# A change to a kernel

A Trainium2 kernel in raw Bass. Each change is traced through the code before it is run; then its result is given, and at the end why.

## The inputs

From the reference program:

~~~python
D_MODEL = 1024
BATCH = 1
SEQ = 1024
DEPTH = 1
DEC_BATCH = 1
DEC_SEQ = 64
PAST_LEN = 512
CHUNK = 64
QBLOCK = 128
EPS = 1e-6
MLA_HEADS = 8
Q_LORA = 256
KV_LORA = 128
NOPE_DIM = 64
ROPE_DIM = 32
V_DIM = 64
QK_DIM = NOPE_DIM + ROPE_DIM
ATT_WIDTH = MLA_HEADS * V_DIM
ROPE_BASE = 10000.0
GM_HEADS = 8
GM_HEAD_DIM = 64
GM_WIDTH = GM_HEADS * GM_HEAD_DIM
GM_CHUNK = 128
MIX_WIDTH = ATT_WIDTH + GM_WIDTH
IN_COLS = Q_LORA + KV_LORA + ROPE_DIM + 2 * GM_WIDTH
N_GROUPS = 4
EXPERTS_PER_GROUP = 8
N_EXPERTS = N_GROUPS * EXPERTS_PER_GROUP
TOP_K = 2
D_EXPERT = 256
MOE_BLOCK = 128
kernel_name = "hymba_mla_gmlp_hmoe_stream_step"
_drawn_inputs = setup_inputs
def setup_inputs(seed: int = 0) -> dict:
    key = jax.random.key(seed)
    ks = iter(jax.random.split(key, 40))
    def nrm(shape, scale):
        return jax.random.normal(next(ks), shape, jnp.float32) * scale
    def gain(shape):
        return 1.0 + nrm(shape, 0.02)
    L, D = DEPTH, D_MODEL
    return {
        "x_prompt": nrm((BATCH, SEQ, D), 1.0),
        "x_sample": nrm((DEC_BATCH, DEC_SEQ, D), 1.0),
        "cache_ckv": nrm((L, DEC_BATCH, PAST_LEN, KV_LORA), 1.0),
        "cache_krope": nrm((L, DEC_BATCH, PAST_LEN, ROPE_DIM), 1.0),
        "c_prompt": nrm((BATCH, D), 1.0),
        "c_sample": nrm((DEC_BATCH, D), 1.0),
        "w_ada": nrm((L, D, 6 * D), 0.3 * D ** -0.5),
        "b_ada": nrm((L, 6 * D), 0.01),
        "g_norm_mix": gain((L, D)),
        "w_in": nrm((L, D, IN_COLS), D ** -0.5),
        "g_q_lat": gain((L, Q_LORA)),
        "w_uq": nrm((L, Q_LORA, MLA_HEADS * QK_DIM), Q_LORA ** -0.5),
        "g_kv_lat": gain((L, KV_LORA)),
        "w_ukv": nrm((L, KV_LORA, MLA_HEADS * (NOPE_DIM + V_DIM)), KV_LORA ** -0.5),
        "g_qnorm": gain((L, QK_DIM)),
        "g_knorm": gain((L, QK_DIM)),
        "g_ln_v": gain((L, GM_WIDTH)),
        "b_ln_v": nrm((L, GM_WIDTH), 0.02),
        "w_spatial": nrm((L, GM_HEADS, GM_CHUNK, GM_CHUNK), GM_CHUNK ** -0.5),
        "b_spatial": gain((L, GM_HEADS, GM_CHUNK)),
        "g_out_attn": gain((L, ATT_WIDTH)),
        "g_out_gmlp": gain((L, GM_WIDTH)),
        "w_out": nrm((L, MIX_WIDTH, D), MIX_WIDTH ** -0.5),
        "g_norm_ffn": gain((L, D)),
        "w_router_group": nrm((L, D, N_GROUPS), D ** -0.5),
        "b_router_group": nrm((L, N_GROUPS), 0.01),
        "w_router_expert": nrm((L, D, N_EXPERTS), D ** -0.5),
        "b_router_expert": nrm((L, N_EXPERTS), 0.01),
        "w_gate_e": nrm((L, N_EXPERTS, D, D_EXPERT), D ** -0.5),
        "w_up_e": nrm((L, N_EXPERTS, D, D_EXPERT), D ** -0.5),
        "w_down_e": nrm((L, N_EXPERTS, D_EXPERT, D), D_EXPERT ** -0.5),
    }
def setup_inputs(seed=0):
    import zlib
    import numpy as np
    out = dict(_drawn_inputs(seed))
    spreads = {}
    factors = {'b_ada': 3.529,
     'g_q_lat': 8.0,
     'g_kv_lat': 7.297,
     'g_qnorm': 8.0,
     'g_knorm': 8.0,
     'g_ln_v': 2.8,
     'b_ln_v': 2.97,
     'b_spatial': 8.0,
     'g_out_attn': 8.0,
     'g_out_gmlp': 8.0,
     'g_norm_ffn': 8.0,
     'b_router_group': 8.0,
     'b_router_expert': 8.0}
    for name, (base, spread) in spreads.items():
        noise = np.random.default_rng([zlib.crc32(name.encode()), seed]).standard_normal(out[name].shape)
        drawn = base * np.exp(spread * noise) if base else spread * noise
        out[name] = __import__('jax').numpy.asarray(drawn.astype(out[name].dtype))
    for name, factor in factors.items():
        out[name] = (out[name] * factor).astype(out[name].dtype)
    return out
~~~

## The kernel

This version passes the check below. Parts that the changes do not touch are left out, as marked.

~~~python
from contextlib import ExitStack
import numpy as np
import concourse.bass as bass
from concourse import mybir
F32 = mybir.dt.float32
BF16 = mybir.dt.bfloat16
I32 = mybir.dt.int32
U32 = mybir.dt.uint32
ALU = mybir.AluOpType
ACT = mybir.ActivationFunctionType
AXX = mybir.AxisListType.X
P = 128
D = 1024
KD = D // P
NT = 8
SEQ = NT * P
DEC = 64
TOK = SEQ + DEC
PAST = 512
NC_ = PAST // P
H = 8
QL, KVL, RD, ND, VD = 256, 128, 32, 64, 64
QK = ND + RD
LAT = QL + KVL + RD
GW = 512
EPS = 1e-6
NG, EG = 4, 8
NE = NG * EG
DE = 256
MAXOV = (2 * TOK) // P - 1
NB = NE + MAXOV
YROWS = NB * P
ZROWS = MAXOV * P // NT
assert ZROWS * NT == MAXOV * P and ZROWS % P == 0
ADA_COLS = 256
ADA_CHUNKS = 6 * D // ADA_COLS
NEG = -1e30
ROWS = [P] * NT + [DEC]
# ... lines 39 to 44 stand in the diff
class Serial:
    def __init__(self, eng, step):
        self.eng, self.step = eng, step
        self.off = 0
    def __call__(self, ins, signal=None):
        s = signal or self.step
        s.n += 1
        ins.then_inc(s.sem, 1)
        self.eng.wait_ge(s.sem, s.n + (self.off if s is self.step else 0))
class Banks:
    def __init__(self, tiles, filled, freed, order):
        self.tiles, self.filled, self.freed = tiles, filled, freed
        self.at, total, uses = {}, [0] * len(tiles), [0] * len(tiles)
        for n, (tag, readers) in enumerate(order):
            b = n % len(tiles)
            assert tag not in self.at, tag
            self.at[tag] = (b, uses[b], total[b])
            uses[b] += 1
            total[b] += readers
        self.total = total
    def claim(self, pe, tag):
        b, _, before = self.at[tag]
# ... lines 67 to 93 left out
def build_in(nc, a, o, ctx):
    def sem(name):
        return nc.alloc_semaphore(name)
    cursor = [(nc.sbuf_base + 63) // 64 * 64]
    def sb(name, shape, dt=F32):
        n = int(np.prod(shape[1:])) * (2 if dt == BF16 else 4)
        t = nc.alloc_sbuf_tensor_at(name, list(shape), dt, offset=cursor[0])
        cursor[0] += (n + 31) // 32 * 32
        assert cursor[0] <= nc.sbuf_usable_end, (name, cursor[0])
        return t
# ... lines 104 to 109 left out
    q_d = nc.dram_tensor("q_scratch", (TOK, H * QK), F32).ap()
    k_d = nc.dram_tensor("k_scratch", (KEYROWS, H * QK), F32).ap()
# ... lines 112 to 118 left out
    ident = sb("ident", [P, P])
# ... lines 120 to 138 left out
    W_uq = sb("W_uq", [P, 2, H * QK])
    W_ukv = sb("W_ukv", [P, H * (ND + VD)])
# ... lines 141 to 154 left out
    qh = sb("qh", [P, H, QK])
    kh = sb("kh", [P, 2, H, QK])
    vh = sb("vh", [P, 2, H, VD])
    gm = sb("gm", [P, GW])
    junk = sb("junk", [P, D])
    ada_acc = sb("ada_acc", [P, 2, ADA_COLS])
    zeros = sb("zeros", [P, D // 2])
    cn = sb("cn", [P, NC_, P])
    latT_c = sb("latT_c", [P, NC_, P])
    sq_q = sb("sq_q", [P, H, QK])
    sq_k = sb("sq_k", [P, H, ND])
    rot = sb("rot", [P, H, RD])
    rot2 = sb("rot2", [P, H, RD])
    krot = sb("krot", [P, RD])
    ctmp = sb("ctmp", [P, RD])
    wsp = sb("wsp", [P, H, P])
    wspT = sb("wspT", [P, H, P])
    ln_g = sb("ln_g", [P, GW])
    ln_b = sb("ln_b", [P, GW])
    rope_q = sb("rope_q", [P, NT, 2 * RD])
    rope_k = sb("rope_k", [P, NT, 2 * RD])
    grope = sb("grope", [P, 2, 2 * RD])
# ... lines 177 to 183 stand in the diff
    x_att = sb("x_att", [P, 2, D])
    prob = sb("prob", [P, 2, SEQ])
    probT = sb("probT", [P, 2, NT, P])
    mT = sb("mT", [P, KD, P])
    attn = sb("attn", [P, GW])
    h2 = sb("h2", [P, D])
    h2T = sb("h2T", [P, KD, P])
    gate_a = sb("gate_a", [P, D])
    A2 = sb("A2", [P, D])
    B2 = sb("B2", [P, D])
    assert cursor[0] <= nc.sbuf_usable_end
    cursor[0] = stage_base
    tmp2 = sb("tmp2", [P, D])
    junk2 = sb("junk2", [P, D])
# ... lines 198 to 212 stand in the diff
    WG = sb("WG", [P, SLOTS, KD, DE])
    WU = sb("WU", [P, SLOTS, KD, DE])
    WD = sb("WD", [P, SLOTS, 2, D])
    xg = sb("xg", [P, 2, D])
    xT = sb("xT", [P, KD, P])
    sg = sb("sg", [P, DE])
    hid = sb("hid", [P, DE])
    hidT = sb("hidT", [P, 2, P])
    yb = sb("yb", [P, 2, D])
    gi = sb("gi", [P, 2], I32)
    YBUF = 3
    y1b = sb("y1b", [P, YBUF, D])
    y2b = sb("y2b", [P, YBUF, D])
    gate_m = sb("gate_m", [P, 2, D])
    route_base = cursor[0]
    x2_all = sb("x2_all", [P, NT + 1, D])
    cursor[0] = route_base
    E1 = sb("E1", [P, NT + 1, NE])
    E2 = sb("E2", [P, NT + 1, NE])
    E = sb("E", [P, NT + 1, NE])
    big = sb("big", [P, NT + 1, NE])
    big2 = sb("big2", [P, NT + 1, NE])
    base = sb("base", [P, NT + 1, NE])
    rt = sb("rt", [P, 24, NT + 1, EG])
    cnt = sb("cnt", [P, 8, NE])
    cmp_ = sb("cmp", [P, NE, MAXOV])
    onehot = sb("onehot", [P, 2, NT + 1, P])
    bhot = sb("bhot", [P, 2, NT + 1, 2, NB])
    thr = sb("thr", [P, MAXOV])
    ovf = sb("ovf", [P, MAXOV + 1])
    posf = sb("posf", [P, 2, NT + 1])
    ri = sb("ri", [P, 2, NT + 1], I32)
    bi = sb("bi", [P, 2, NT + 1], I32)
    rf = sb("rf", [P, 2, NT + 1])
    bf = sb("bf", [P, 2, NT + 1])
    s_params = sem("params_loaded")
    s_c = sem("c_loaded")
    s_ada = [sem(f"ada_chunk_loaded{i}") for i in range(3)]
    s_cache = sem("cache_loaded")
    s_wkv = sem("w_ukv_loaded")
    s_wlat = sem("w_in_lat_loaded")
    s_wgu = sem("w_in_gate_loaded")
    s_wgv = sem("w_in_value_loaded")
    s_wuq = sem("w_uq_loaded")
    s_wout = sem("w_out_loaded")
# ... lines 258 to 264 stand in the diff
    s_cT = sem("cache_transposed")
    s_fold1 = sem("gains_folded")
    s_wsp = sem("spatial_weights_ready")
    s_lss = sem("latent_square_sums_ready")
    s_rx = sem("router_exponents_ready")
    s_ry = sem("router_exponentials_ready")
    s_A1 = sem("mix_scale_ready")
    s_aused = [sem(f"ada_chunk_used{i}") for i in range(3)]
    s_modT = sem("ada_columns_ready")
    s_rope = sem("rotary_tables_loaded")
    s_ss = sem("x_square_sum_ready")
    s_xn = sem("x_normed")
    s_hTa = sem("hT_by_act")
    s_hTv = sem("hT_by_dve")
    s_lat = sem("latents_copied")
    s_latn = sem("latents_normed")
    s_latT = sem("latents_transposed")
    s_sqk = sem("k_squares_and_v_ready")
    s_u = sem("u_ready")
    s_gv = sem("gelu_v_ready")
    s_vr = sem("v_rows_ready")
# ... lines 286 to 289 left out
    s_out1 = {k: sem(f"stored_{k}") for k in ("lat0", "lat1", "k0", "k1", "v0", "v1", "q", "gm", "vs")}
# ... lines 291 to 294 left out
    s_rs = sem("reciprocal_roots_ready")
    act_step, dve_step, pool_step = (Signal(sem(f"{n}_step")) for n in ("act", "dve", "pool"))
# ... lines 297 to 321 left out
        order1 += [(("q0", t), 2), (("q1", t), 2)]
    order1 += [(("ada", j), 1) for j in END_ADA[:2]] + kv_use(NT) + [(("mix", NT), 1)]
    order1 += [(("ada", j), 1) for j in END_ADA[2:]] + [(("adaT", END_ADA[0]), 1)]
    b1 = Banks(psum, f1, e1, order1)
    s_ld2 = {k: [sem(f"{k}_reloaded{i}") for i in range(4 if k == "k" else 2)] for k in ("q", "k", "gm", "x")}
    s_vl = [sem(f"v_reloaded{i}") for i in range(2)]
    s_wr = sem("router_weights_loaded")
    s_qkT = sem("q_and_k_transposed")
    s_keys = sem("key_tile_consumed")
    s_S = [sem(f"scores_ready{i}") for i in range(2)]
    s_nmax = sem("row_max_ready")
    s_prob = sem("probabilities_ready")
    s_PT = sem("probabilities_transposed")
    s_Ofree = sem("attention_copied")
    s_mrg = sem("merged_ready")
    s_mT = sem("merged_transposed")
    s_y = sem("out_projection_done")
    s_x2 = sem("residual_ready")
    s_x2sq = sem("residual_square_sum_ready")
    s_yfree = sem("out_projection_read")
    s_h2 = sem("ffn_input_ready")
# ... lines 343 to 348 stand in the diff
    s_end2 = sem("attended")
    seq = [SAMPLE] + list(range(NT))
    key_tiles = {SAMPLE: [9 + c for c in range(NC_)] + [SAMPLE]} | {t: [t] for t in range(NT)}
    def slot0(t):
        return NT - NC_ - 1 if t == SAMPLE else 0
    def kslot(t, kt):
        return t if t < NT else slot0(t) + (kt - 9 if kt >= 9 else NC_)
    def nkeys(t):
        return PAST + DEC if t == SAMPLE else P * (t + 1)
    def blocks(t):
        n = nkeys(t)
        return [(b, min(P, n - P * b)) for b in range((n + P - 1) // P)]
    OUT_PARTS = [(0, 0, 3), (0, 3, 6), (0, 6, KD), (1, 0, 2), (1, 2, 4), (1, 4, 6), (1, 6, KD)]
    sums = lambda s: 16 if s % 2 == 0 else 64
    LAST = len(seq) - 1
    def beside(s, h):
        work = []
        if s == 0 and h in (2, 3):
            work += [("vectors", h - 2, 0)]
        if s >= 2 and h < 3:
            work += [("W_out", s - 2, 4 + h)]
# ... lines 370 to 377 left out
        if s < LAST and h == 5:
            work += [("prep", s + 1, 0)]
        return work
    closing = [("W_out", LAST - 1, i) for i in range(4, 7)] + [("mT", LAST, 0)] + [("W_out", LAST, i) for i in range(3)] + [("h2T", LAST - 1, 0)]
    closing += [("W_out", LAST, i) for i in range(3, 7)] + [("router", LAST - 1, 0), ("h2T", LAST, 0), ("router", LAST, 0)]
    def uses(work, s, _):
        t = seq[s]
        if work == "prep":
            return [((f"kT{half}", kt), 1) for kt in key_tiles[t] for half in range(2)] + [((f"qT{half}", t), 1) for half in range(2)]
# ... lines 387 to 392 left out
    for s, t in enumerate(seq):
# ... lines 394 to 432 left out
    prompt_or_sample = lambda t: 1 if t == SAMPLE else 0
    def bcast(ap, shape):
        return ap.broadcast_to(list(shape))
# ... lines 436 to 440 left out
    def store_tail(sp, s):
        t = seq[s]
        R = ROWS[t]
# ... lines 444 to 448 left out
    def _(sp):
# ... lines 450 to 461 left out
        sp.dma_start(cck[:, :, KVL:KVL + RD], w["cache_krope"][0, 0].rearrange("(c p) n -> p c n", p=P)).then_inc(s_cache, 16)
# ... lines 463 to 473 left out
        def store_kv(kt):
            R = P if kt != SAMPLE else DEC
# ... lines 476 to 481 left out
        def store_gm(t):
            R = ROWS[t]
            if t == SAMPLE:
# ... lines 485 to 488 left out
        for t in range(NT + 1):
# ... lines 490 to 496 left out
            if t < NT:
# ... lines 498 to 502 left out
                sp.dma_start(yb_d[z:z + ZROWS].rearrange("(p j) (a n) -> p (j a) n", p=P, a=2),
                             zeros[:].unsqueeze(1).broadcast_to([P, 2 * ZROWS // P, D // 2])).then_inc(s_zst, 16)
# ... lines 505 to 519 left out
        for k, m in (("lat0", 2 * (NT // 2 + 1)), ("lat1", 2 * (NT // 2)), ("k0", (NT + 2 + NC_) // 2), ("k1", (NT + 1 + NC_) // 2), ("v0", (NT + 2 + NC_) // 2), ("v1", (NT + 1 + NC_) // 2), ("q", NT + 1), ("gm", NT + 1), ("vs", 1)):
            sp.wait_ge(s_out1[k], 16 * m)
        sp.wait_ge(s_zst, 16 * NT)
        sp.sem_inc(s_end1, 1)
        sp.wait_ge(s_end1, 4)
        nk = 0
        def new_keys(s):
            nonlocal nk
            t = seq[s]
            for i, kt in enumerate(key_tiles[t]):
                r = P if kt != SAMPLE else DEC
# ... lines 531 to 537 left out
            if s >= 2:
                sp.wait_ge(s_heads, s - 1)
            for kt in key_tiles[t]:
                r = P if kt != SAMPLE else DEC
# ... lines 542 to 545 left out
        sp.dma_start(b_r[:, 0:NG], bcast(w["b_router_group"], [P, NG])).then_inc(s_wr, 16)
        sp.dma_start(b_r[:, NG:], bcast(w["b_router_expert"], [P, NE])).then_inc(s_wr, 16)
        for s, t in enumerate(seq):
            R = ROWS[t]
            if s < LAST:
# ... lines 551 to 558 left out
        store_tail(sp, LAST - 1)
        store_tail(sp, LAST)
        for i in range(2):
            sp.wait_ge(s_st2[f"x2_{i}"], 16 * len(range(i, len(seq), 2)))
        sp.wait_ge(s_st2["h2"], 16 * len(seq))
        sp.sem_inc(s_end2, 1)
# ... lines 565 to 573 left out
        def store_y(b, par):
            sp.wait_ge(s_ya, b + 1)
            sp.wait_ge(s_yv, b + 1)
            sp.dma_start(yb_d[bass.ds(b * P, P)] if not isinstance(b, int) else yb_d[b * P:(b + 1) * P], yb[:, par]).then_inc(s_yst[par], 16)
# ... lines 578 to 610 left out
        sp.sem_inc(s_end4, 1)
# ... lines 612 to 616 left out
    def _(g):
        do = Serial(g, pool_step)
        do(g.memset(vecs[:], 0.0))
        g.sem_inc(s_const, 1)
        do(g.memset(ident[:], 0.0))
        do(g.affine_select(out=ident[:], in_=ident[:], compare_op=ALU.not_equal, fill=1.0, base=0, pattern=[[-1, P]], channel_multiplier=1))
        g.sem_inc(s_const, 1)
        do(g.iota(iota_f[:], [[1, P]], base=0, channel_multiplier=0, allow_small_or_imprecise_dtypes=True))
        do(g.iota(tok_id[:], [[P, NT + 1]], base=0, channel_multiplier=1, allow_small_or_imprecise_dtypes=True))
        do(g.memset(logits[:], 0.0))
        do(g.memset(tri[:], 1.0))
        do(g.affine_select(out=tri[:], in_=tri[:], compare_op=ALU.is_gt, fill=0.0, base=0, pattern=[[1, P]], channel_multiplier=-1))
# ... lines 629 to 631 left out
        g.sem_inc(s_const, 1)
        n_roots = 0
        def rstd(dst, src):
            nonlocal n_roots
            n_roots += 1
            g.wait_ge(s_ms, n_roots)
            do(g.tensor_scalar(dst, src, EPS, None, ALU.add))
            g.tensor_tensor(dst, dst, mhalf[:dst.shape[0], 0:dst.shape[1]], ALU.pow).then_inc(s_rs, 1)
        rstd(st[:, 16:20], st[:, 8:12])
        rstd(st[:, 2:3], st[:, 0:1])
        for t in range(NT + 1):
            R = ROWS[t]
            rstd(st[:R, 14:16], st[:R, 12:14])
            if t < NT:
                r = ROWS[t + 1]
                n = (t + 1) % 2
                rstd(st[:r, 2 + n:3 + n], st[:r, n:n + 1])
            for _ in kvs(t):
                rstd(st[:P, 32:40], st[:P, 32:40])
            if t:
                rstd(st[:P, 41:42], st[:P, 41:42])
            rstd(st[:R, 50:51], st[:R, 49:50])
            rstd(st[:R, 52:60], st[:R, 52:60])
        rstd(st[:DEC, 32:40], st[:DEC, 32:40])
# ... lines 656 to 665 stand in the diff
                rstd(st2[:r, 42:43], st2[:r, 42:43])
# ... lines 667 to 672 stand in the diff
        g.wait_ge(s_tab, 1)
        def gather(b, par, start):
            idx = rowtok_i[:, b:b + 1] if isinstance(b, int) else rowtok_i[:, bass.ds(b, 1)]
            if not start:
                g.wait_ge(s_xTp, b - 1)
            do(g.tensor_copy(gi[:, par:par + 1], idx))
            g.sem_inc(s_idx, 1)
            g.indirect_dma_start(xg[:, par], None, h2_d, bass.IndirectOffsetOnAxis(gi[:, par:par + 1].bitcast(U32), 0)).then_inc(s_xg[par], 16)
        gather(0, 0, True)
        gather(1, 1, True)
        with g.Fori(0, (NE - 2) // 2) as i:
            do.off = i * 2
            for u in range(2):
                gather(i * 2 + (2 + u), u, False)
        do.off = 0
        pool_step.n += (NE - 2) // 2 * 2 - 2
        n_ov = g.value_load(ovf_i[0:1, MAXOV:MAXOV + 1], min_val=0, max_val=MAXOV)
        n0 = pool_step.n
        def overflow(j):
            g.wait_ge(s_xTp, NE - 1 if isinstance(j, int) else j + NE)
# ... lines 693 to 695 left out
            g.sem_inc(s_idx, 1)
# ... lines 697 to 699 left out
        for t in range(NT + 1):
# ... lines 701 to 703 left out
            for k, dst in enumerate((y1b, y2b)):
                g.indirect_dma_start(dst[:R, t % YBUF], None, yb_d, bass.IndirectOffsetOnAxis(pos_i2[:R, k, t:t + 1].bitcast(U32), 0)).then_inc(s_g1[t % YBUF], 16)
    @block.tensor
    def _(pe):
        mm = nc.tensor.matmul
        tr = lambda out, in_, r: nc.tensor.transpose(out, in_, ident[:r, :r])
        def ada(j):
# ... lines 711 to 714 left out
            for k in range(KD):
                ins = mm(ps[0:2, 0:ADA_COLS], c_act[:, k, :], ada_w[:, j % 3, k, :], start=(k == 0), stop=(k == KD - 1))
            b1.full(ins, ("ada", j))
        def adaT(js):
# ... lines 719 to 721 left out
            for i, j in enumerate(js):
                for n in range(ADA_COLS // P):
                    c = 2 * (2 * i + n)
                    if j in DVE_ADA:
                        for v in range(2):
                            ins = mm(ps[:, c + v:c + v + 1], ada_acc[:, v, n * P:(n + 1) * P], ones[:, 0:1], start=True, stop=True)
# ... lines 728 to 730 left out
        def kv(kt):
            R = P if kt != SAMPLE else DEC
            lhs = latT_c[:, kt - 9, :] if kt >= 9 else latT[:, 2, :R]
            for half in range(2):
                ps = b1.claim(pe, (f"kv{half}", kt))
                ins = mm(ps[:R, :], lhs, W_ukv[:, half * 512:(half + 1) * 512], start=True, stop=True)
# ... lines 737 to 746 left out
        def proj(t, name, c0, n):
            R = ROWS[t]
            ps = b1.claim(pe, (name, t))
            for k in range(KD):
                ins = mm(ps[:R, 0:n], hT[:, t % 2, k, :R], W_in[:, k, c0:c0 + n], start=(k == 0), stop=(k == KD - 1))
            b1.full(ins, (name, t))
        def mix(t):
# ... lines 754 to 758 left out
            for h in range(H):
                ins = mm(ps[:R, h * 64:(h + 1) * 64], wspT[:R, h, :R], vrows[:R, h * 64:(h + 1) * 64], start=True, stop=True)
# ... lines 761 to 778 left out
        for half in range(2):
# ... lines 780 to 783 left out
        for t in range(NT + 1):
# ... lines 785 to 810 left out
            if t == 0:
                pe.wait_ge(s_wgv, 16)
            proj(t, "gv", LAT + GW, GW)
            if t < NT:
                for j in loop_ada(t)[:-1]:
                    ada(j)
            pe.wait_ge(s_latT, t + 1)
            if t == 0:
                pe.wait_ge(s_fold1, 2)
            for half in range(2):
                ps = b1.claim(pe, (f"q{half}", t))
                n = H * QK // 2
                for k in range(2):
                    ins = mm(ps[:R, 0:n], latT[:, k, :R], W_uq[:, k, half * n:(half + 1) * n], start=(k == 0), stop=(k == 1))
                b1.full(ins, (f"q{half}", t))
        for j in END_ADA[:2]:
            ada(j)
        kv(NT)
        mix(NT)
        for j in END_ADA[2:]:
            ada(j)
# ... lines 832 to 838 stand in the diff
            R, n = ROWS[t], nkeys(t)
            u = s * H + h
            bank = scores(u)
# ... lines 842 to 857 stand in the diff
            R, bl = ROWS[t], blocks(t)
            u = s * H + h
            pe.wait_ge(s_prob, u + 1)
            for j in range((len(bl) + 3) // 4):
                ps = b2.claim(pe, ("PT", t, h, j))
                for b, r in bl[4 * j:4 * j + 4]:
                    ins = tr(ps[:r, (b % 4) * P:(b % 4) * P + R], prob[:R, u % 2, b * P:b * P + r], R)
                b2.full(ins, ("PT", t, h, j))
        def O(s, h):
            t = seq[s]
            R, bl = ROWS[t], blocks(t)
            u = s * H + h
            pe.wait_ge(s_PT, u + 1)
            if h == 0:
                nv[s % 2] += len(key_tiles[t])
                pe.wait_ge(s_vl[s % 2], 16 * nv[s % 2])
            if h == 0 and s:
                pe.wait_ge(s_Ofree, s)
            for b, r in bl:
                ins = mm(psum[7][:R, h * VD:(h + 1) * VD], probT[:r, u % 2, b, :R], vall[:r, slot0(t) + b, h * VD:(h + 1) * VD],
                         start=(b == 0), stop=(b == len(bl) - 1))
            if h == H - 1:
                ins.then_inc(s_heads, 1)
        def mT_(s):
            t = seq[s]
# ... lines 883 to 889 left out
        def out_(s, part):
            R = ROWS[seq[s]]
# ... lines 892 to 896 left out
            for k in range(first, end):
                ins = mm(psum[6][:R, :], mT[:, k, :R], W_out[:, k, half * 512:(half + 1) * 512], start=(k == 0), stop=(k == KD - 1))
            if end == KD:
                ins.then_inc(s_y, 1)
        def h2T_(s):
            t = seq[s]
# ... lines 903 to 909 left out
        def router(s):
            t = seq[s]
# ... lines 912 to 916 left out
            for k in range(KD):
                ins = mm(ps[:R, 0:NG + NE], h2T[:, k, :R], w_r[:, k, :], start=(k == 0), stop=(k == KD - 1))
            b2.full(ins, ("rt", t))
        def prep(s):
            nonlocal nk
            t = seq[s]
            R = ROWS[t]
            for kt in key_tiles[t]:
                r = P if kt != SAMPLE else DEC
                pe.wait_ge(s_ld2["k"][nk % KBUF], 16 * (nk // KBUF + 1))
                for half in range(2):
                    ps = b2.claim(pe, (f"kT{half}", kt))
                    for j in range(4):
                        ins = tr(ps[:QK, j * P:j * P + r], kbuf[:r, nk % KBUF, 4 * half + j, :], r)
                    b2.full(ins, (f"kT{half}", kt))
                nk += 1
            pe.wait_ge(s_ld2["q"][s % 2], 16 * (s // 2 + 1))
            for half in range(2):
                ps = b2.claim(pe, (f"qT{half}", t))
                for j in range(4):
                    ins = tr(ps[:QK, j * P:j * P + R], qbuf[:R, s % 2, 4 * half + j, :], R)
                b2.full(ins, (f"qT{half}", t))
        def rows_of_vectors(s):
            for j in range(6):
                which, half = j // 2, j % 2
                ps = b2.claim(pe, ("bc", s, j))
                for i in range(4):
                    k = 4 * half + i
                    src = (modT[:, 16 + k, 1 - s:2 - s], A2T[:, k, 1 - s:2 - s], modT[:, 24 + k, 1 - s:2 - s])[which]
                    ins = tr(ps[:, i * P:(i + 1) * P], src.broadcast_to([P, P]), P)
# ... lines 947 to 952 left out
        for s in range(len(seq)):
            for h in range(H):
                PT(s, h)
                if s * H + h + 2 < len(seq) * H:
# ... lines 957 to 961 left out
        O(LAST, H - 1)
# ... lines 963 to 975 left out
        mm(psum[0][:, 0:(NT + 1) * NE], tri[:], flat, start=True, stop=True)
        mm(psum[1][:, 0:(NT + 1) * NE], ones[:], flat, start=True, stop=True).then_inc(s_rank, 1)
        for k in range(2):
            pe.wait_ge(s_hot, k + 1)
            for t in range(NT + 1):
                R = ROWS[t]
                ins = mm(psum[2][:, 0:2 * NB], onehot[:R, k, t, :], bhot[:R, k, t].rearrange("p a b -> p (a b)"),
# ... lines 983 to 986 left out
        def xT4(b, par, nth):
            pe.wait_ge(s_xg[par], nth)
            for half in range(2):
                for j in range(4):
                    k = 4 * half + j
                    ins = tr(psum[half][:, j * P:(j + 1) * P], xg[:, par, k * P:(k + 1) * P], P)
            ins.then_inc(s_xTp, 1)
        def gu(b, slot, nth):
# ... lines 995 to 997 left out
            for k in range(KD):
                mm(psum[2][:, 0:DE], xT[:, k, :], WG[:, slot, k, :], start=(k == 0), stop=(k == KD - 1))
            for k in range(KD):
                ins = mm(psum[3][:, 0:DE], xT[:, k, :], WU[:, slot, k, :], start=(k == 0), stop=(k == KD - 1))
# ... lines 1002 to 1007 left out
        def down(b, slot):
# ... lines 1009 to 1012 left out
            for half in range(2):
                for k in range(2):
                    ins = mm(psum[5 + half][:], hidT[:, k, :], WD[:, slot, k, half * 512:(half + 1) * 512], start=(k == 0), stop=(k == 1))
# ... lines 1016 to 1040 left out
    def x2_squares(act, s, do, sig):
        R = ROWS[seq[s]]
        act.wait_ge(s_x2, s + 1)
        do(nc.scalar.activation(junk2[:R], x_att[:R, s % 2], ACT.Square, scale=D ** -0.5, accum_out=st2[:R, 40:41]), sig[id(s_x2sq)])
    @block.scalar
    def _(act):
        do = Serial(act, act_step)
        A = nc.scalar.activation
# ... lines 1049 to 1054 left out
        for r, src, k in rows:
            act.dma_start(vecs[r:r + k, :], src).then_inc(s_vec, 16)
        for r, name in ((R_GQ, "g_qnorm"), (R_GK, "g_knorm")):
            act.dma_start(vecs[r:r + 1, 0:QK], w[name]).then_inc(s_vec, 16)
        act.wait_ge(s_c, 32)
        do(A(c_act[:].rearrange("p k v -> p v k"), c_in[:], ACT.Silu), Signal(s_cact))
        act.dma_start(rope_q[:], w["rope_table"].rearrange("(t p) c -> p t c", p=P)).then_inc(s_rope, 16)
        for i, name in enumerate(("g_qnorm", "g_knorm")):
            for to, frm, k in ((0, 0, RD), (RD, RD // 2, RD // 2), (RD + RD // 2, 0, RD // 2)):
                act.dma_start(grope[:, i, to:to + k], bcast(w[name][:, ND + frm:ND + frm + k], [P, k])).then_inc(s_rope, 16)
        act.dma_start(wsp[:], w["w_spatial"][0].rearrange("h t s -> t h s")).then_inc(s_params, 16)
        act.dma_start(ln_g[:], bcast(w["g_ln_v"], [P, GW])).then_inc(s_params, 16)
        act.dma_start(ln_b[:], bcast(w["b_ln_v"], [P, GW])).then_inc(s_params, 16)
        def done(ins, sem):
            ins.then_inc(sem, 1)
        def kv(kt):
            R = P if kt != SAMPLE else DEC
            n = key_order.index(kt)
            for half in range(2):
                ps = b1.read(act, (f"kv{half}", kt))
                v = ps[:R].rearrange("p (h n) -> p h n", n=ND + VD)
# ... lines 1076 to 1079 left out
                done(A(sq_k[:R, 4 * half:4 * half + 4], v[:, :, 0:ND], ACT.Square), b1.free((f"kv{half}", kt)))
                done(A(vh[:R, n % 2, 4 * half:4 * half + 4], v[:, :, ND:], ACT.Copy), b1.free((f"kv{half}", kt)))
            act.wait_ge(b1.free(("kv1", kt)), b1.at[("kv1", kt)][2] + 2)
            act.wait_ge(b1.free(("kv0", kt)), b1.at[("kv0", kt)][2] + 2)
            act.sem_inc(s_sqk, 1)
        def x_squares(t):
            R = ROWS[t]
            act.wait_ge(s_x[t % 2], 16 * (t // 2 + 1))
            do(A(junk[:R], xbuf[:R, t % 2], ACT.Square, scale=D ** -0.5, accum_out=st[:R, t % 2:t % 2 + 1]), sig[id(s_ss)])
        def hT_half(t):
# ... lines 1090 to 1094 left out
            for j in range(4):
                k = 4 + j
                ins = A(hT[:, t % 2, k, :R], ps[:, j * P:j * P + R], ACT.Identity, bias=modT[:, k, v:v + 1], scale=A1[:, k, v:v + 1])
# ... lines 1098 to 1102 left out
            act.sem_inc(s_hTa, 1)
        def ada(j):
# ... lines 1105 to 1107 left out
            ins = A(ada_rows(j), ps[0:2, 0:ADA_COLS], ACT.Copy)
            done(ins, b1.free(("ada", j)))
            act.wait_ge(b1.free(("ada", j)), b1.at[("ada", j)][2] + 1)
            act.sem_inc(s_aused[j % 3], 1)
        for j in range(SETUP_ADA):
            ada(j)
            if j == 1:
                act.wait_ge(s_cache, 32)
                for c in range(NC_):
                    do(A(junk[:, 0:KVL], cck[:, c, 0:KVL], ACT.Square, scale=KVL ** -0.5, accum_out=st[:, 8 + c:9 + c]))
                act.sem_inc(s_css, 1)
# ... lines 1119 to 1121 left out
        for t in range(NT + 1):
# ... lines 1123 to 1127 left out
            done(A(lat[:R, t % 2], ps[:R, 0:LAT], ACT.Copy), b1.free(("lat", t)))
            act.wait_ge(b1.free(("lat", t)), b1.at[("lat", t)][2] + 1)
            act.sem_inc(s_lat, 1)
            if t:
                act.wait_ge(s_latn, t)
            do(A(junk[:R, 0:QL], lat[:R, t % 2, 0:QL], ACT.Square, scale=QL ** -0.5, accum_out=st[:R, 12:13]))
            do(A(junk[:R, 0:KVL], lat[:R, t % 2, QL:QL + KVL], ACT.Square, scale=KVL ** -0.5, accum_out=st[:R, 13:14]))
            act.sem_inc(s_lss, 1)
# ... lines 1136 to 1142 left out
            done(A(u_sb[:R, t % 2], ps[:R, :], ACT.Gelu_apprx_tanh), b1.free(("u", t)))
            act.wait_ge(b1.free(("u", t)), b1.at[("u", t)][2] + 1)
            act.sem_inc(s_u, 1)
# ... lines 1146 to 1150 left out
            done(A(gv[:R], ps[:R, :], ACT.Gelu_apprx_tanh), b1.free(("gv", t)))
            act.wait_ge(b1.free(("gv", t)), b1.at[("gv", t)][2] + 1)
            act.sem_inc(s_gv, 1)
            if t < NT:
                for j in loop_ada(t)[:-1]:
                    ada(j)
            if t:
                act.wait_ge(s_qh, t)
            for half in range(2):
                ps = b1.read(act, (f"q{half}", t))
                done(A(sq_q[:R, 4 * half:4 * half + 4], ps[:R, 0:384].rearrange("p (h n) -> p h n", n=QK), ACT.Square), b1.free((f"q{half}", t)))
            for half in range(2):
                act.wait_ge(b1.free((f"q{half}", t)), b1.at[(f"q{half}", t)][2] + 1)
            act.sem_inc(s_sqq, 1)
        for j in END_ADA[:2]:
            ada(j)
        kv(NT)
        for j in END_ADA[2:]:
            ada(j)
        act.sem_inc(s_end1, 1)
        act.wait_ge(s_end1, 4)
        nk = 0
        def turn(tag, half, dst, r, par=0):
# ... lines 1174 to 1182 stand in the diff
        def prep(s):
            t = seq[s]
            for kt in key_tiles[t]:
                r = P if kt != SAMPLE else DEC
                turn(("kT0", kt), 0, kslot(t, kt) * P, r)
                turn(("kT1", kt), 1, kslot(t, kt) * P, r)
                act.sem_inc(s_keys, 1)
            if s >= 2:
                act.wait_ge(s_heads, s - 1)
            turn(("qT0", t), 0, None, ROWS[t], s % 2)
            turn(("qT1", t), 1, None, ROWS[t], s % 2)
            act.sem_inc(s_qkT, 1)
        def exps(s, h):
            t = seq[s]
            R, n, u, c = ROWS[t], nkeys(t), s * H + h, sums(s) + h
            act.wait_ge(s_nmax, u + 1)
            if u >= 2:
                act.wait_ge(s_PT, u - 1)
            bank = scores(u)
            if n > 512:
                do(A(prob[:R, u % 2, 0:512], psum[bank][:R, :], ACT.Exp, bias=st2[:R, h:h + 1], accum_out=st2[:R, c:c + 1]))
                do(A(prob[:R, u % 2, 512:n], psum[bank + 1][:R, 0:n - 512], ACT.Exp, bias=st2[:R, h:h + 1], accum_out=st2[:R, c + 8:c + 9]), sig[id(s_prob)])
            else:
                do(A(prob[:R, u % 2, 0:n], psum[bank][:R, 0:n], ACT.Exp, bias=st2[:R, h:h + 1], accum_out=st2[:R, c:c + 1]), sig[id(s_prob)])
        prep(0)
        for s in range(len(seq)):
# ... lines 1209 to 1215 left out
        for s in (LAST - 1, LAST):
            x2_squares(act, s, do, sig)
        act.sem_inc(s_end2, 1)
        act.wait_ge(s_end2, 4)
        for v in range(2):
            act.wait_ge(s_gmp, v + 1)
            for half in range(2):
                do(A(gate_m[:, v, half * 512:(half + 1) * 512], psum[4 + half][:], ACT.Copy))
            act.sem_inc(s_gmr, 1)
        act.wait_ge(s_rx, 1)
        do(A(rt[:, 1, :, 0:NG], rt[:, 0, :, 0:NG], ACT.Exp))
        do(A(rt[:, 3, :, 0:1], rt[:, 2, :, 0:1], ACT.Exp))
        act.sem_inc(s_ry, 1)
        do(A(sg[0:1, 0:1], ident[0:1, 0:1], ACT.Silu))
        act.wait_ge(s_tab, 1)
        def xT_half(b):
            act.wait_ge(s_xTp, b + 1)
            A(xT[:, 4:8, :], psum[1][:].rearrange("p (k n) -> p k n", n=P), ACT.Copy).then_inc(s_xTa, 1)
            act.wait_ge(s_xTa, b + 1)
        def silu(b):
# ... lines 1236 to 1238 left out
            A(sg[:], psum[2][:, 0:DE], ACT.Silu).then_inc(s_sg, 1)
            act.wait_ge(s_sg, b + 1)
        def y_half(b, par, nth):
            act.wait_ge(s_down, b + 1)
            if nth is not None:
                act.wait_ge(s_yst[par], nth)
            ww = roww[:, b:b + 1] if isinstance(b, int) else roww[:, bass.ds(b, 1)]
            A(yb[:, par, 0:512], psum[5][:], ACT.Copy, scale=ww).then_inc(s_ya, 1)
# ... lines 1247 to 1271 left out
    def _(dve):
        do = Serial(dve, dve_step)
        V = nc.vector
        def signal(s):
            dve.sem_inc(s, 1)
        def rstd(beside=0, n=[0]):
            n[0] += 1
            dve.sem_inc(s_ms, 1)
            ada_products(beside)
            dve.wait_ge(s_rs, n[0])
        def last_read(ins, tag, banks=b1):
# ... lines 1283 to 1294 left out
        def ada(js):
# ... lines 1296 to 1299 left out
            last_read(V.tensor_tensor(modT[:, c:c + n, :], ps[:, 0:2 * n].rearrange("p (n v) -> p n v", v=2),
                                      bcast(vT[:, R_BADA + c:R_BADA + c + n].unsqueeze(2), [P, n, 2]), ALU.add), tag)
            dve.sem_inc(s_modT, len(js))
        ada_at = [0, 0, 0, 0]
        def ada_products(n):
            for _ in range(n):
# ... lines 1306 to 1321 left out
                if i == 2 * KD - 1:
                    dve.wait_ge(dve_step.sem, dve_step.n)
                    dve.sem_inc(s_aused[j % 3], 1)
# ... lines 1325 to 1341 left out
        def turn(dst, src, table, pt, R, n):
            C = bcast(table[:R, pt:pt + 1, 0:RD], [R, n, RD])
            half = RD // 2
            do(V.tensor_tensor(rot[:R, 0:n], src, C, ALU.mult))
            for i in range(2):
                Sn = bcast(table[:R, pt:pt + 1, RD + half * i:RD + half * (i + 1)], [R, n, half])
                do(V.tensor_tensor(rot2[:R, 0:n, half * i:half * (i + 1)], src[:, :, half * (1 - i):half * (2 - i)], Sn, ALU.mult))
            do(V.tensor_tensor(dst, rot[:R, 0:n], rot2[:R, 0:n], ALU.add))
        def kv(kt):
            R = P if kt != SAMPLE else DEC
            n = key_order.index(kt)
            if kt >= 9:
                kr = cck[:R, kt - 9:kt - 8, KVL:KVL + RD]
# ... lines 1355 to 1358 left out
            turn(krot[:R].unsqueeze(1), kr, rope_k, pt, R, 1)
# ... lines 1360 to 1362 left out
            do(V.tensor_scalar(st[:R, 32:40], st[:R, 32:40], st[:R, 30:31], 1.0 / QK, ALU.add, ALU.mult))
# ... lines 1364 to 1366 left out
            for half in range(2):
                ps = b1.read(dve, (f"kv{half}", kt))
                v = ps[:R].rearrange("p (h n) -> p h n", n=ND + VD)[:, :, 0:ND]
                last_read(V.tensor_tensor(kh[:R, n % 2, 4 * half:4 * half + 4, 0:ND], v,
                                          bcast(st[:R, 32 + 4 * half:36 + 4 * half].unsqueeze(2), [R, 4, ND]), ALU.mult), (f"kv{half}", kt))
            do(V.tensor_tensor(kh[:R, n % 2, :, ND:], bcast(krot[:R].unsqueeze(1), [R, H, RD]), bcast(st[:R, 32:40].unsqueeze(2), [R, H, RD]), ALU.mult))
# ... lines 1373 to 1384 left out
        do(V.tensor_tensor(A1[:], A1[:], bcast(vT[:, R_G1:R_G1 + 8].unsqueeze(2), [P, KD, 2]), ALU.mult))
# ... lines 1386 to 1394 left out
        do(V.tensor_tensor(rope_k[:], rope_q[:], bcast(grope[:, 1:2, :], [P, NT, 2 * RD]), ALU.mult))
        do(V.tensor_tensor(rope_q[:], rope_q[:], bcast(grope[:, 0:1, :], [P, NT, 2 * RD]), ALU.mult))
        def late_constants():
# ... lines 1398 to 1401 left out
            do(V.memset(wspT[DEC:P, :, 0:DEC], 0.0))
# ... lines 1403 to 1407 left out
        def mix(t):
# ... lines 1409 to 1412 left out
            last_read(V.tensor_tensor(gm[:R].rearrange("p (h n) -> p h n", n=64), ps[:R].rearrange("p (h n) -> p h n", n=64),
                                      bcast(vT[:R, R_BSP:R_BSP + 8].unsqueeze(2), [R, H, 64]), ALU.add), ("mix", t))
# ... lines 1415 to 1419 left out
        for t in range(NT + 1):
# ... lines 1421 to 1451 left out
            do(V.tensor_scalar(st[:R, 52:60], st[:R, 52:60], 1.0 / QK, None, ALU.mult))
# ... lines 1453 to 1455 left out
            for half in range(2):
                ps = b1.read(dve, (f"q{half}", t))
                last_read(V.tensor_tensor(qh[:R, 4 * half:4 * half + 4], ps[:R, 0:384].rearrange("p (h n) -> p h n", n=QK),
                                          bcast(st[:R, 52 + 4 * half:56 + 4 * half].unsqueeze(2), [R, 4, QK]), ALU.mult), (f"q{half}", t))
            turn(qh[:R, :, ND:], qh[:R, :, ND:], rope_q, t if t < NT else NC_, R, H)
# ... lines 1461 to 1472 left out
        do(V.tensor_tensor(gqk[0:ND], vT[0:ND, R_GQ:R_GQ + 1], vT[0:ND, R_GK:R_GK + 1], ALU.mult))
        do(V.memset(gqk[ND:QK], 1.0))
        do(V.tensor_scalar(gqk[0:QK], gqk[0:QK], QK ** -0.5, None, ALU.mult))
        do(V.tensor_scalar(A2T[:], modT[:, 32:40, :], 1.0, None, ALU.add))
        do(V.tensor_tensor(A2T[:], A2T[:], bcast(vT[:, R_G2:R_G2 + 8].unsqueeze(2), [P, KD, 2]), ALU.mult))
# ... lines 1478 to 1480 left out
        rows_of = lambda s: rows_a[0 if seq[s] == SAMPLE else 1]
        def residual(s, half):
            R = ROWS[seq[s]]
# ... lines 1484 to 1491 left out
        def tail_norm(s):
            R = ROWS[seq[s]]
# ... lines 1494 to 1500 left out
        def h2T_(s):
            t = seq[s]
# ... lines 1503 to 1508 left out
        def router(s):
            t = seq[s]
# ... lines 1511 to 1515 left out
        def mT_(s):
            t = seq[s]
# ... lines 1518 to 1523 left out
        def row_max(s, h):
            t = seq[s]
# ... lines 1526 to 1536 left out
        def PT(s, h):
            t = seq[s]
            R, u = ROWS[t], s * H + h
            for j in range((len(blocks(t)) + 3) // 4):
# ... lines 1541 to 1545 left out
                src = ps[:].rearrange("p (k n) -> p k n", n=P)
                ops = []
                if full:
                    ops.append(V.tensor_copy(probT[:, u % 2, 4 * j:4 * j + len(full), :R], src[:, 0:len(full), :R]))
                    if part:
                        do(ops.pop())
                for b, r in part:
                    ops.append(V.tensor_copy(probT[:r, u % 2, b, :R], src[:r, b % 4, :R]))
                last_read(ops[-1], tag, b2)
            signal(s_PT)
        def attention_rows(s):
            t = seq[s]
# ... lines 1558 to 1561 left out
            dve.wait_ge(s_heads, s + 1)
            do(V.tensor_tensor(attn[:R].rearrange("p (h n) -> p h n", n=VD), psum[7][:R].rearrange("p (h n) -> p h n", n=VD),
                               bcast(st2[:R, c:c + 8].unsqueeze(2), [R, H, VD]), ALU.mult))
# ... lines 1565 to 1587 left out
        for s in range(len(seq)):
            for h in range(H):
                PT(s, h)
                if s * H + h + 2 < len(seq) * H:
# ... lines 1592 to 1598 left out
        attention_rows(LAST)
        for i, job in enumerate(closing):
            if i == 4:
                tail_norm(LAST - 1)
            if job == ("h2T", LAST, 0):
                tail_norm(LAST)
            work(*job)
        dve.sem_inc(s_end2, 2)
# ... lines 1607 to 1611 left out
        def first_max(dst, vals, m, n, desc):
            do(V.tensor_reduce(m, vals, AXX, ALU.max))
            do(TT(T(20, n), vals, bcast(m, [P, NTT, n]), ALU.is_equal))
            do(TT(T(20, n), T(20, n), desc, ALU.mult))
            do(V.tensor_reduce(col(21), T(20, n), AXX, ALU.max))
            do(TT(dst, T(20, n), bcast(col(21), [P, NTT, n]), ALU.is_equal))
        do(TS(rt[:, 19, 0, :], iota_f[:, 0:EG], -1.0, float(EG), ALU.mult, ALU.add))
        desc = lambda n: bcast(rt[:, 19, 0:1, 0:n], [P, NTT, n])
        lg = logits[:, :, 0:NG]
        first_max(T(4, NG), lg, col(5), NG, desc(NG))
        do(TT(T(0, NG), lg, bcast(col(5), [P, NTT, NG]), ALU.subtract))
        le = logits[:, :, NG:].rearrange("p t (g e) -> p t g e", e=EG)
        do(TT(big[:].rearrange("p t (e g) -> p t g e", g=NG), le, bcast(T(4, NG).unsqueeze(3), [P, NTT, NG, EG]), ALU.mult))
        do(V.tensor_reduce(T(6), big[:].rearrange("p t (e g) -> p t e g", g=NG), AXX, ALU.add))
        first_max(T(7), T(6), col(8), EG, desc(EG))
        do(TS(T(9), T(7), NEG, None, ALU.mult))
# ... lines 1628 to 1631 left out
        g4 = bcast(T(4, NG).unsqueeze(3), [P, NTT, NG, EG])
        for dst, src in ((E1, 7), (E2, 10)):
            do(TT(dst[:].rearrange("p t (g e) -> p t g e", e=EG), g4, bcast(T(src).unsqueeze(2), [P, NTT, NG, EG]), ALU.mult))
            do(V.memset(dst[DEC:P, NT, :], 0.0))
# ... lines 1636 to 1645 left out
        do(V.memset(base[:, 0, :], 0.0))
        for t in range(1, NTT):
            do(TT(base[:, t, :], base[:, t - 1, :], big2[:, t - 1, :], ALU.add))
        do(TT(cnt[:, 0, :], base[:, NT, :], big2[:, NT, :], ALU.add))
        do(TT(base[:], base[:], psum[0][:, 0:NTT * NE].rearrange("p (t e) -> p t e", e=NE), ALU.add))
        do(TS(cmp_[:, 0, 0:MAXOV], iota_f[:, 0:MAXOV], float(P), float(P), ALU.mult, ALU.add))
        do(V.tensor_copy(thr[:], cmp_[:, 0, 0:MAXOV]))
        do(TT(cmp_[:], bcast(cnt[:, 0, :].unsqueeze(2), [P, NE, MAXOV]), bcast(thr[:].unsqueeze(1), [P, NE, MAXOV]), ALU.is_gt))
        do(V.tensor_reduce(cnt[:, 1, :], cmp_[:], AXX, ALU.add))
        src, dst = 1, 2
        k = 1
        do(V.tensor_copy(cnt[:, 2, :], cnt[:, 1, :]))
        src, dst = 2, 3
        while k < NE:
            do(V.tensor_copy(cnt[:, dst, 0:k], cnt[:, src, 0:k]))
            do(TT(cnt[:, dst, k:], cnt[:, src, k:], cnt[:, src, 0:NE - k], ALU.add))
            src, dst = dst, src
            k *= 2
        incl = src
# ... lines 1665 to 1668 left out
        do(TS(big[:], base[:], float(P), None, ALU.is_ge))
        do(TT(big[:], big[:], bcast(cnt[:, 6:7, :], [P, NTT, NE]), ALU.mult))
        do(TT(big[:], big[:], base[:], ALU.add))
        do(TT(big[:], big[:], bcast(cnt[:, 5:6, :], [P, NTT, NE]), ALU.add))
# ... lines 1673 to 1680 left out
        for kk in range(2):
            do(TT(onehot[:, kk], bcast(iota_f[:].unsqueeze(1), [P, NTT, P]), bcast(rf[:, kk, :].unsqueeze(2), [P, NTT, P]), ALU.is_equal))
            hot = bhot[:, kk, :, 0, :]
            do(TT(hot, bcast(iota_f[:, 0:NB].unsqueeze(1), [P, NTT, NB]), bcast(bf[:, kk, :].unsqueeze(2), [P, NTT, NB]), ALU.is_equal))
            do(TT(bhot[:, kk, :, 1, :], hot, bcast(rt[:, 14 + kk, :, 0:1], [P, NTT, NB]), ALU.mult))
            do(TT(hot, hot, bcast(tok_id[:].unsqueeze(2), [P, NTT, NB]), ALU.mult))
            signal(s_hot)
        do(TT(cmp_[:].rearrange("p e j -> p j e"), bcast(cnt[:, incl, :].unsqueeze(1), [P, MAXOV, NE]),
              bcast(iota_f[:, 0:MAXOV].unsqueeze(2), [P, MAXOV, NE]), ALU.is_le))
# ... lines 1690 to 1713 left out
        def y_half(b, par, nth):
            dve.wait_ge(s_down, b + 1)
            if nth is not None:
                dve.wait_ge(s_yst[par], nth)
            ww = roww[:, b:b + 1] if isinstance(b, int) else roww[:, bass.ds(b, 1)]
            V.tensor_scalar(yb[:, par, 512:], psum[6][:], ww, None, ALU.mult).then_inc(s_yv, 1)
# ... lines 1720 to 1762 left out
_OUTS = [(1, SEQ, D), (1, DEC, D), (1, 1, SEQ, KVL), (1, 1, SEQ, RD), (1, 1, DEC, KVL), (1, 1, DEC, RD), (1, 1, DEC, GW)]
def rope_table():
    half = RD // 2
    inv = (np.float32(1.0) / (np.float32(10000.0) ** (np.arange(half, dtype=np.float32) / np.float32(half)))).astype(np.float32)
    ang = np.arange(SEQ, dtype=np.float32)[:, None] * inv[None, :]
    c, s = np.cos(ang).astype(np.float32), np.sin(ang).astype(np.float32)
    return np.concatenate([c, c, -s, s], axis=1)
def kernel(**inputs):
# ... lines 1771 to 1779 left out
    aps["rope_table"] = nc.dram_tensor("rope_table", (SEQ, 2 * RD), F32, kind="ExternalInput").ap()
# ... lines 1781 to 1784 left out
~~~

## The check

Each version is built for the chip and then run in the instruction-level simulator with its race detector on. The run must end, and the outputs must be finite and agree with the reference within bounds. A version can fail by a data race, a semaphore race, a deadlock, NaN or inf, wrong values, a read of memory that it has not written, or a refusal by the build. The simulator fills memory that was never written with NaN and refuses most reads of bytes that still belong to an earlier tile. The race detector takes semaphore waits and drains, with what follows from them, as order. Queue order serves between TensorE's matmuls and transposes, except in the row-tile case below; on another engine it does not order a compute instruction's write after an earlier compute instruction's read, whatever the distance. It also counts as data races, when nothing orders them, two engines on one PSUM bank and 32-partition quadrant, reads included; two matmuls from different row tiles of one tiling mode into one bank and quadrant; and two Pool instructions in which different Q7 cores both read or both write the same 16 partitions, the cores being counted from each operand's start partition. A wait on an engine's compute instruction covers its earlier compute instructions. Most reads of SBUF or PSUM bytes last written under another tensor's name are refused, padding included.

## Change 1, to the kernel above

~~~diff
--- before.py
+++ after.py
@@ -39,6 +39,7 @@
 SAMPLE = NT
 KEYROW = [P * t for t in range(NT)] + [SEQ + PAST] + [SEQ + P * c for c in range(NC_)]
 KEYROWS = SEQ + PAST + DEC
+KM = ND + RD + NT
 class Signal:
     def __init__(self, sem):
         self.sem, self.n = sem, 0
@@ -177,7 +178,7 @@
     cck = sb("cck", [P, NC_, KVL + RD])
     st = sb("st", [P, 64])
     cursor[0] = keep_out
-    kT = sb("kT", [QK, H, SEQ])
+    kT = sb("kT", [KM, H, SEQ])
     vall = sb("vall", [P, NT, H * VD])
     qbuf = sb("qbuf", [P, 2, H, QK])
     merged = sb("merged", [P, 2, D])
@@ -198,15 +199,14 @@
     junk_v2 = sb("junk_v2", [P, GW])
     bc_next = sb("bc_next", [P, 3, D])
     w_r = sb("w_r", [P, KD, NG + NE])
-    qT = sb("qT", [QK, 2, H, P])
+    qT = sb("qT", [KM, 2, H, P])
     KBUF = 4
     kbuf = sb("kbuf", [P, KBUF, H, QK])
     b_r = sb("b_r", [P, NG + NE])
     st2 = sb("st2", [P, 80])
     gqk = sb("gqk", [P, 1])
     A2T = sb("A2T", [P, KD, 2])
-    mask_l = sb("mask_l", [1, P], BF16)
-    mask_r = sb("mask_r", [1, DEC], BF16)
+    first_rows = sb("first_rows", [KM, P])
     assert cursor[0] <= keep_out, cursor[0]
     cursor[0] = stage_base
     SLOTS = 4
@@ -258,7 +258,6 @@
     s_x = [sem(f"x_loaded{i}") for i in range(2)]
     s_const = sem("pool_constants_ready")
     s_cact = sem("silu_c_ready")
-    s_setup2 = sem("constants_ready")
     s_vec = sem("vectors_loaded")
     s_css = sem("cache_square_sums_ready")
     s_cn = sem("cache_normed")
@@ -343,6 +342,8 @@
     s_h2T = sem("ffn_input_transposed")
     s_heads = sem("tile_heads_done")
     s_fold = sem("attend_constants_ready")
+    s_kmask = sem("key_mask_rows_ready")
+    s_qmask = sem("query_mask_rows_ready")
     s_st2 = {k: sem(f"stored_{k}") for k in ("x2_0", "x2_1", "h2")}
     f2 = [sem(f"ring_filled{i}") for i in range(2)]
     e2 = [sem(f"ring_freed{i}") for i in range(2)]
@@ -656,10 +657,21 @@
         rstd(st[:DEC, 41:42], st[:DEC, 41:42])
         g.sem_inc(s_end1, 1)
         g.wait_ge(s_end1, 4)
-        do(g.memset(mask_l[0:1, :], 0.0))
-        do(g.memset(mask_l[0:1, 0:DEC], 1.0))
-        do(g.memset(mask_r[0:1, :], NEG))
-        g.sem_inc(s_setup2, 1)
+        do(g.memset(first_rows[QK:KM, :], 0.0))
+        do(g.memset(first_rows[QK:KM, 0:DEC], 1.0))
+        def query_mask(s):
+            t = seq[s]
+            if s >= 2:
+                g.wait_ge(s_heads, s - 1)
+            g.wait_ge(s_rs, n_roots)
+            g.tensor_scalar(qT[QK:KM, s % 2], bcast(first_rows[QK:KM].unsqueeze(1), [NT, H, P]),
+                            ident[QK:KM, QK + t:QK + t + 1], None, ALU.mult).then_inc(s_qmask, 1)
+        query_mask(1)
+        do(g.memset(kT[QK:KM, 0, :], NEG))
+        do(g.affine_select(out=kT[QK:KM, 0, :], in_=kT[QK:KM, 0, :], compare_op=ALU.is_ge, fill=0.0, base=-DEC, pattern=[[1, SEQ]], channel_multiplier=-P))
+        do(g.affine_select(out=kT[QK:KM, 0, :], in_=kT[QK:KM, 0, :], compare_op=ALU.is_ge, fill=0.0, base=P - 1, pattern=[[-1, SEQ]], channel_multiplier=P))
+        do(g.tensor_copy(kT[QK:KM, 1:H, :], bcast(kT[QK:KM, 0:1, :], [NT, H - 1, SEQ])))
+        g.sem_inc(s_kmask, 1)
         for s, t in enumerate(seq):
             if s:
                 r = ROWS[seq[s - 1]]
@@ -667,6 +679,8 @@
             if s >= 2:
                 r = ROWS[seq[s - 2]]
                 rstd(st2[:r, 41:42], st2[:r, 40:41])
+            if 1 <= s < LAST:
+                query_mask(s + 1)
         rstd(st2[:, 42:43], st2[:, 42:43])
         for s in (LAST - 1, LAST):
             rstd(st2[:ROWS[seq[s]], 41:42], st2[:ROWS[seq[s]], 40:41])
@@ -832,7 +846,6 @@
         adaT(END_ADA)
         pe.wait_ge(s_end1, 4)
         pe.wait_ge(s_fold, 1)
-        pe.wait_ge(s_setup2, 1)
         nk, nv = 0, [0, 0]
         def S(s, h):
             t = seq[s]
@@ -842,16 +855,17 @@
             k0 = slot0(t) * P
             if h == 0:
                 pe.wait_ge(s_qkT, s + 1)
+                if s:
+                    pe.wait_ge(s_qmask, s)
+                if s == 1:
+                    pe.wait_ge(s_kmask, 1)
             if u >= 2:
                 pe.wait_ge(s_prob, u - 1)
+            depth = QK if t == SAMPLE else KM
             for c0 in range(0, n, 512):
                 m = min(512, n - c0)
                 out = psum[bank + c0 // 512]
-                final = c0 + m == n
-                masked = final and t != SAMPLE
-                ins = mm(out[:R, 0:m], qT[:, s % 2, h, :R], kT[:, h, k0 + c0:k0 + c0 + m], start=True, stop=not masked)
-                if masked:
-                    ins = mm(out[:R, m - DEC:m], mask_l[0:1, :R], mask_r[0:1, :], start=False, stop=True)
+                ins = mm(out[:R, 0:m], qT[:depth, s % 2, h, :R], kT[:depth, h, k0 + c0:k0 + c0 + m], start=True, stop=True)
             ins.then_inc(s_S[u % 2], 1)
         def PT(s, h):
             t = seq[s]
@@ -1174,9 +1188,9 @@
             ps = b2.read(act, tag)
             src = ps[:QK, :].rearrange("p (h n) -> p h n", n=P)[:, :, :r]
             if dst is None:
-                ins = A(qT[:, par, 4 * half:4 * half + 4, :r], src, ACT.Copy, scale=gqk[0:QK, 0:1])
+                ins = A(qT[:QK, par, 4 * half:4 * half + 4, :r], src, ACT.Copy, scale=gqk[0:QK, 0:1])
             else:
-                ins = A(kT[:, 4 * half:4 * half + 4, dst:dst + r], src, ACT.Copy)
+                ins = A(kT[:QK, 4 * half:4 * half + 4, dst:dst + r], src, ACT.Copy)
             ins.then_inc(b2.free(tag), 1)
             act.wait_ge(b2.free(tag), b2.at[tag][2] + 1)
         act.wait_ge(s_fold, 1)
~~~

### Trace

1. Hunks in order.
 - `KM = ND + RD + NT` = 64 + 32 + 8 = 104, with QK = 96.
 - `kT` and `qT` grow from 96 to 104 partitions, with free sizes unchanged.
 - `mask_l` and `mask_r` go, and `first_rows` [104, 128] F32 comes.
 - `s_setup2` goes, and `s_kmask` and `s_qmask` come.
 - Pool builds mask rows in `first_rows`, `qT` and `kT` on partitions 96..103, and calls `query_mask(s + 1)` in its loop.
 - PE drops the `s_setup2` wait and waits on the new semaphores in `S`. It contracts over 96 or 104 rows and drops the mask matmul.
 - ACT's `turn` writes only `[:QK]`.

2. Does the new product equal the old mask? The old one added NEG to keys m-64..m-1 of the final chunk for query rows 0..63.
 - The new key row j holds NEG after `memset`. The first select keeps it where key - 64 - 128j >= 0, and the second where 127 - key + 128j >= 0. What remains is keys 128j+64..128j+127.
 - The sense of the select (kept when true, `fill` when false) is that of the `ident` build, where `not_equal` with fill 1.0 gives the diagonal.
 - Query row j is `first_rows` (1 for columns 0..63, else 0) times `ident[96+j, 96+t]`, so it is nonzero only for j = t.
 - t = 0: row 0, keys 64..127 of n = 128. t = 3: keys 448..511 of n = 512. t = 7: keys 960..1023, the tail of the second 512 chunk.
 - Each equals the old range. Other rows give 0 times a finite -1e30, which is a zero and not a NaN.

3. Does `channel_multiplier` count from the operand's start partition? If it were absolute, j would be 96..103, the first select would keep nothing, and the mask would vanish. The check counts Pool's cores from each operand's start partition, and the Trainium skill's page on DVE state counts engine channels from the instruction's start partition. The printed code has only starts at 0, so relative counting is the consistent reading but is not proved by a line. This stays a small residual risk.

4. Shapes and legality.
 - The output `qT[96:104, s%2]` is [8, 8, 128]. The input `first_rows[96:104].unsqueeze(1)` broadcasts to the same, and the scalar is [8, 1] fp32 on the same partitions.
 - The largest `ident` column is 96 + 7 = 103, below 128.
 - The copy into `kT[QK:KM, 1:H]` is [8, 7, 1024] from [8, 1, 1024], and source and destination do not overlap.
 - All operands are in SBUF, start at partition 96 and stay in the last quadrant.
 - The matmul has 104 contraction rows on both sides from partition 0. Its outputs are at most 512 fp32, one bank, with `start` and `stop` both true. No second group opens in the bank.

5. Are all bytes read at depth 104 written under these names? For s = 1, t = 0, PE reads `kT[:104, h, 0:128]` and `qT[:104, 1, h, :128]`. Rows 0..95 come from `turn`. Rows 96..103 of `kT` are written for all 8 heads and 1024 columns, and those of `qT` for all heads and 128 columns. `first_rows` is written on 96..103 only and read only there. The sample tile uses depth 96, so it touches no mask row. These addresses belonged to the first stage, and Pool writes them after `g.wait_ge(s_end1, 4)`, the same gate that ACT passes before its own `kT` writes.

6. PE order on the key rows. `do(...)` waits for each step, then `g.sem_inc(s_kmask, 1)` fires. PE waits on it at s = 1, h = 0, and later tiles follow on the same queue. `kT` mask rows are never rewritten. While Pool fills them, ACT and PE use rows 0..95, so the partitions are disjoint.

7. Counts of `s_qmask`. `query_mask(1)` gives 1. Loop trips s = 1..7 give 2..8. `S(s, 0)` waits for s: 1 at s = 1, 5 at s = 5, 8 at s = LAST = 8. Every wait is met by the matching increment.

8. Write after read on `qT`. `query_mask(s)` overwrites parity s%2, which PE read for tile s-2. It waits `s_heads >= s - 1`, given by `O(s-2, 7)`, which PE issues after every `S(s-2, h)`. For s = 2 that is `s_heads >= 1`. For s = 8 it is 7, the end of s = 6. Closed.

9. Could two Pool instructions on different Q7 cores meet on partitions 96..111? `query_mask` starts at 96, so core 0 serves it there, while an `rstd` on 128 rows starting at 0 uses core 6 there.
 - Before it: `g.wait_ge(s_rs, n_roots)` waits for the last pow, and that pow carries the increment.
 - After `query_mask(1)`: the next instruction is `memset` at start 96, the same core. The `do` wait after it covers `query_mask(1)` too, as a wait on an engine's compute instruction covers its earlier compute instructions.
 - After `query_mask(s+1)` in the loop there is no Pool wait on it. The next `rstd` waits `s_ms` from DVE for tile s, whose `attention_rows` passes `dve.wait_ge(s_heads, s + 1)`. That needs `O(s, 7)`.
 - PE issues `S(s+1, 0)` at (s, 6), where `s*H + h + 2` reaches (s+1)*8, and there waits `s_qmask >= s + 1`, before `O(s, 7)`.
 - So at s = 1 the order runs `query_mask(2)`, PE, `s_heads` = 2, DVE, Pool's next `rstd`. At s = 7 it is `query_mask(8)` and `s_heads` = 8. The cross-engine chain closes it.

10. Can that chain block itself? In trip s Pool first does the roots for `attention_rows(s-1)` and, from s = 2, `tail_norm(s-2)`, then `query_mask(s+1)`. PE needs it at (s, 6).
 - DVE must therefore reach `tail_norm(s-2)` before its `row_max` for `S(s+1, 0)` at (s, 6). The lines placing it, 370 to 377 and 1592 to 1598, are left out.
 - The printed part puts W_out parts 4..6 of s-2 at h = 0, 1, 2. `closing` repeats this order with mT fourth and `tail_norm` at i == 4, which points to about h = 4. That is ahead of h = 6, though only by inference.
 - For s = 1 there is no tail norm. `query_mask(1)` precedes the loop and needs only finished roots.

11. Removed wait: `s_setup2` guarded only `mask_l` and `mask_r` in the printed lines, and both are gone. Space: 256 + 128 bytes leave and 512 come, a growth of 128 bytes per partition. The total cannot be formed. One semaphore more in net is small.

12. Weighing. Values, counts, initialisation and buffer reuse all close. The riskiest new access is the unwaited `query_mask(s + 1)` beside the next `rstd` on other Q7 cores, closed by `pe.wait_ge(s_qmask, s)` ahead of `O(s, 7)` and by `dve.wait_ge(s_heads, s + 1)`. What stays open is the unseen position of `tail_norm`, a possible deadlock, and the channel base of `affine_select`. The forecast is a pass.

Verdict before the run: it passes the check (chance of passing: 83 in 100).

### Result

The version passed the check. It also gave the right result on a Trainium2 chip.

## Why change 1 passed

A near version failed with a data race:

~~~text
RaceCondition: Serialization hazard (Pool instruction with Q7 core 6 reading SBUF partitions 96-111 then Pool instruction with Q7 core 0 reading SBUF partitions 96-111): the earlier instruction is Pool instruction #153 and engine Pool is only synchronized with Pool instructions through #152 when the current instruction issues; two Q7 cores both reading, or both writing, the same 16 SBUF partitions at the same time can corrupt data and hang the Pool engine (seen on trn2 hardware). Make the Pool engine wait for the earlier instruction's completion before it issues the current one.
Earlier instruction:
[cut]
~~~

From that version to this one:

~~~diff
--- before.py
+++ after.py
@@ -664,4 +664,5 @@
             if s >= 2:
                 g.wait_ge(s_heads, s - 1)
+            g.wait_ge(s_rs, n_roots)
             g.tensor_scalar(qT[QK:KM, s % 2], bcast(first_rows[QK:KM].unsqueeze(1), [NT, H, P]),
                             ident[QK:KM, QK + t:QK + t + 1], None, ALU.mult).then_inc(s_qmask, 1)
~~~

The fragile place is the Pool work just before each `query_mask`. `rstd` ends in a `g.tensor_tensor(..., ALU.pow).then_inc(s_rs, 1)` with no Pool wait after it. On a 128-row operand starting at partition 0, core 6 serves partitions 96-111. `query_mask` reads `first_rows[QK:KM]` and `ident[QK:KM, ...]` from partition 96, so core 0 serves the same group there.

Queue order does not separate the cores. `g.wait_ge(s_rs, n_roots)` does: only the pow increments `s_rs`, and `n_roots` counts every `rstd` so far.

The near version lacks exactly that line. Its message names core 6 reading 96-111, then core 0 reading them, with Pool synchronized only through #152 while the earlier instruction is #153. The likely pair is the pow of `rstd(st2[:r, 41:42], st2[:r, 40:41])` in trip s = 3, the first with r = 128 as the last root, and `query_mask(4)`. In trip s = 2 that root covers 64 rows, so only cores 0 to 3. Before `query_mask(1)` the two `do(g.memset(first_rows...))` calls already wait for earlier work.

The deciding rule, cores counted from each operand's start partition, comes from the check; the message applies it.

The trace in hindsight. The forecast was right. Step 9 decided it: it names the core 6 and core 0 overlap and closes the earlier side with `g.wait_ge(s_rs, n_roots)`. Step 12 then ranks another place first, "the unwaited `query_mask(s + 1)` beside the next `rstd`"; the near run broke on the other side, at the pow before `query_mask`.

The recounts hold: keys 448..511 for t = 3, `s_qmask` reaching 8, growth of 128 bytes.

Step 10 rested on left-out lines for the place of `tail_norm`. Step 9's later-side chain also leans on the unseen loop body that issues `S` and on unseen lines of `attention_rows`. Step 3 guessed the channel base of `affine_select`. The pass settles these three in the simulator, and the correct chip result supports the mask's values.

To carry over. When a change adds a Pool instruction whose operand starts at a partition other than 0, map its cores from that start and check that a Pool wait or an explicit drain covers the completion of every earlier Pool instruction in which a different Q7 core reads the same 16 partitions that it reads, or writes the same 16 that it writes, even if both only read there.
